# A change to a kernel

A Trainium2 kernel in raw Bass. Each change is traced through the code before it is run; then its result is given, and at the end why.

## The inputs

From the reference program:

~~~python
D_MODEL = 1024
BATCH = 1
SEQ = 512
DEPTH = 1
D_CONV = 1024
CONV_K = 31
D_RNN = 1280
LRU_HEADS = 16
LRU_BLOCK = D_RNN // LRU_HEADS
LRU_CONV_K = 4
LRU_C = 8.0
D_FF = ((int(math.ceil(8 * D_MODEL / 3)) + 255) // 256) * 256
IN_SPLITS = (2 * D_CONV, D_RNN, D_RNN, D_MODEL, D_MODEL)
D_IN = sum(IN_SPLITS)
EPS = 1e-6
D_FF_2 = 2816
N_MOD = 9
GLA_HEADS = 4
GLA_DK = D_MODEL // 2
GLA_DV = D_MODEL
GLA_HK = GLA_DK // GLA_HEADS
GLA_HV = GLA_DV // GLA_HEADS
GLA_RANK = 16
GLA_TAU = 16.0
GLA_CHUNK = 64
FOX_HEADS = 16
FOX_HD = D_MODEL // FOX_HEADS
FOX_W = FOX_HEADS * FOX_HD
Q_BLOCK = 128
SPLITS = (GLA_DK, GLA_DK, GLA_DV, GLA_RANK, GLA_DV, FOX_W, FOX_W, FOX_W, FOX_HEADS, D_MODEL, D_MODEL)
IN_COLS = 2 * GLA_DK + 2 * GLA_DV + GLA_RANK + 3 * FOX_W + FOX_HEADS + 2 * D_MODEL
_drawn_inputs = setup_inputs
def setup_inputs(seed=0):
    out = dict(first_inputs(seed))
    for name, value in second_inputs(seed + 1).items():
        if name != "x":
            out[name + "_2"] = value
    return out
def setup_inputs(seed=0):
    import zlib
    import numpy as np
    out = dict(_drawn_inputs(seed))
    spreads = {}
    factors = {'norm1_g': 4.742,
     'b_in': 2.683,
     'conv_dw_b': 10.443,
     'conv_ln_g': 28.54,
     'conv_ln_b': 29.64,
     'conv_b_out': 20.989,
     'lru_conv_b': 3.307,
     'lru_ba': 29.467,
     'lru_bx': 25.29,
     'norm2_g': 11.569,
     'norm_f_g': 2.668,
     'g_post_2': 3.064,
     'b_a_2': 4.912,
     'b_f_2': 52.408,
     'g_gla_2': 64.879,
     'w_pb_2': 4.3}
    for name, (base, spread) in spreads.items():
        noise = np.random.default_rng([zlib.crc32(name.encode()), seed]).standard_normal(out[name].shape)
        drawn = base * np.exp(spread * noise) if base else spread * noise
        out[name] = __import__('jax').numpy.asarray(drawn.astype(out[name].dtype))
    for name, factor in factors.items():
        out[name] = (out[name] * factor).astype(out[name].dtype)
    return out
~~~

## The kernel

This version passes the check below. Parts that the changes do not touch are left out, as marked.

~~~python
from contextlib import ExitStack
import concourse.bass as bass
from concourse import mybir
F32 = mybir.dt.float32
F32R = mybir.dt.float32r
I32 = mybir.dt.int32
U8 = mybir.dt.uint8
ACT = mybir.ActivationFunctionType
ALU = mybir.AluOpType
AX_X = mybir.AxisListType.X
ds = bass.ds
P = 128
T = 512
D = 1024
KD = D // P
# ... lines 16 to 21 left out
PAD, LPAD = TAPS - 1, LTAPS - 1
EPS = 1e-6
GLA_HEADS, GLA_V = 4, 256
# ... lines 25 to 29 left out
SOME = 4 * P
# ... lines 31 to 45 left out
    p, t, panels, tiles = plan["rv"]
    plan["gab"] = (p + 8, t + 4, panels, tiles)
    return plan, total
PER_TURN = {"rv": (16, 2), "gab": (16, 2)}
def per_turn(name):
    return PER_TURN.get(name, (8, 1))
PLAN, NPANELS = make_plan()
LIES = [("win", 0, 72, 0), ("gates0", 0, 10, 104), ("ga", 0, 16, 72), ("gates1", 0, 10, 122), ("gb", 0, 16, 88),
        ("lruo", 0, 20, 140), ("convo", 0, 8, 114), ("convo", 8, 8, 132)]
X_FINAL = 3 * KD
COLS = {}
NCOLS = 0
for _n, _c in [("norm1_g", 8), ("b_in", 52), ("conv_dw_w", TAPS * 8), ("conv_dw_b", 8), ("conv_ln_g", 8),
               ("conv_ln_b", 8), ("conv_b_out", 8), ("lru_conv_w", LTAPS * 10), ("lru_conv_b", 10),
               ("lru_ba", 10), ("lru_bx", 10), ("lru_lambda", 10), ("norm2_g", 8), ("norm_f_g", 8),
               ("c_2", 8), ("b_ada_2", 72), ("g_pre_2", 24), ("g_post_2", 24), ("b_a_2", 4), ("g_gla_2", 8),
               ("b_f_2", 1)]:
    COLS[_n] = (NCOLS, _c)
    NCOLS += _c
FILL_A = {n: 8 * i for i, n in enumerate(["h1", "u2", "hf1", "hf2", "hmix2", "ob", "hf3"])}
FILL_B = {}
_b = 0
for _n, _c in [("xb", 10), ("yb", 10), ("mix", 8), ("ffn1a", FA), ("ffn1b", FB), ("ffn2a", FA), ("ffn2b", FB), ("oa", 8),
               ("merged", 8), ("ffn3a", FA), ("ffn3b", FB)]:
    FILL_B[_n] = _b
# ... lines 71 to 79 stand in the diff
    GLA_EXP += [f"ef{_l}", f"es{_l}"]
GLA_EXP += ["eo", "ao"] + [f"sq{_n}" for _n in range(4)] + [f"on{_n}" for _n in range(4)]
GLA_MM = [f"m{_l}" for _l in range(8)] + ["o0", "o1", "pv0", "pv1"]
GLA_CP = ["ms"] + [f"c{_l}" for _l in range(8)] + ["ao"]
def build(nc, stream, ada, xT, cols_d, consts_d, masks_d, wa2_d, out, spill_ga, spill_gb, spill_rv):
    ctx = ExitStack()
    with ctx:
        def sb(name, shape, dt=F32):
            return ctx.enter_context(nc.sbuf_tensor(name, shape, dt))
        def sem(name):
            return ctx.enter_context(nc.semaphore(name))
        raw = sb("raw", [P, RING, SOME])
        whi = sb("whi", [P, SRING, SOME], F32R)
        wlo = sb("wlo", [P, SRING, SOME], F32R)
        a_hi = sb("a_hi", [P, KD, T], F32R)
        a_lo = sb("a_lo", [P, KD, T], F32R)
        b_hi = sb("b_hi", [P, FA, T], F32R)
        b_lo = sb("b_lo", [P, FA, T], F32R)
        U_ST, X_ST = PAD + T, LPAD + T
        XR0 = (KD + 1) * U_ST
        X0 = XR0 + (KR + 1) * X_ST
        S0 = X0 + KR * T
        G_END = S0 + 9 * T
        G = sb("G", [P, G_END])
        sq = sb("sq", [P, 2, T])
# ... lines 105 to 118 left out
        def col(name, k):
            at, n = COLS[name]
            return cols[:, at + k:at + k + 1] if isinstance(k, int) else cols[:, ds(k + at, 1)]
        def tiles(at, n):
            return G[:, at:at + n * T].rearrange("p (n t) -> p n t", t=T)
        X = tiles(X0, KD)
        U = G[:, 0:XR0].rearrange("p (n t) -> p n t", t=U_ST)
        XR = G[:, XR0:X0].rearrange("p (n t) -> p n t", t=X_ST)
# ... lines 127 to 138 left out
        VA = G[:, 12 * T:20 * T].rearrange("p (n t) -> p n t", t=D)
# ... lines 140 to 148 left out
        ONH = G[:, 0:8 * T].rearrange("p (h t e) -> p h t e", h=GLA_HEADS, e=GLA_V)
        R2 = G[:, B0:B0 + 8 * T].rearrange("p (n t) -> p n t", t=D)
        VB = VA
# ... lines 152 to 157 left out
        ROWS, FROWS = [slice(0, 64), slice(64, 128)], [slice(64, 96), slice(32, 64)]
# ... lines 159 to 165 left out
        bank = [ctx.enter_context(nc.psum_tensor(f"bank{i}", [P, T], F32)) for i in range(6)]
        pair = ctx.enter_context(nc.psum_tensor("bank6", [P, 2 * T], F32))
# ... lines 168 to 196 left out
        stage_out = [sem("stage_out0"), sem("stage_out1")]
        conv_done = sem("conv_done")
        centred = sem("centred")
        u_silu = sem("u_silu")
        ix_done = sem("ix_done")
        decay = sem("decay")
        var_ready = sem("var_ready")
        root = sem("root")
        lru_done = sem("lru_done")
        first_taps = sem("first_taps")
        lam_e, silc = sem("lam_e"), sem("silc")
        ada_landed = [sem(f"ada_landed{i}") for i in range(ADA_SLOTS)]
        ada_used = sem("ada_used")
        ada_psum = sem("ada_psum")
        out_done = sem("out_done")
        low_out = sem("low_out")
        la_psum, la_z, la_ln = sem("la_psum"), sem("la_z"), sem("la_ln")
        gla_in = sem("gla_in")
        gla_first, gla_exp_first = sem("gla_first"), sem("gla_exp_first")
        gla_exp = sem("gla_exp")
        gla_mm = sem("gla_mm")
        gla_cp = sem("gla_cp")
        fox_nf, fox_s, fox_m, fox_p, fox_t, fox_pt, fox_o, fox_out = (
            sem(f"fox_{n}") for n in ("nf", "s", "m", "p", "t", "pt", "o", "out"))
        ob_t = sem("ob_t")
        rows_out = [sem("rows_out0"), sem("rows_out1")]
        gate2 = sem("gate2")
        f_split, ld_f = sem("f_split"), sem("ld_f")
        ld_r, r_silu = sem("ld_r"), sem("r_silu")
        r_prod = sem("r_prod")
        oa_t = sem("oa_t")
        ld_v = sem("ld_v")
        class Steps:
            def __init__(self, eng, s):
                self.eng, self.s, self.n, self.i, self.per = eng, s, 0, None, 0
            def next(self, ins):
                self.n += 1
                ins.then_inc(self.s, 1)
                self.eng.wait_ge(self.s, self.n if self.i is None else self.i * self.per + self.n)
            def behind(self, ins):
                self.n += 1
                ins.then_inc(self.s, 1)
                self.eng.wait_ge(self.s, self.n - 1 if self.i is None else self.i * self.per + self.n - 1)
            def all(self):
                self.eng.wait_ge(self.s, self.n if self.i is None else self.i * self.per + self.n)
            def begin(self, i, per):
                self.i, self.per, self.at = i, per, self.n
            def end(self, turns):
                assert self.n - self.at == self.per, (self.n - self.at, self.per)
                self.n += self.per * (turns - 1)
                self.i = None
        def wait_used(eng, name, i, s):
            eng.wait_ge(used, i * per_turn(name)[0] + (PLAN[name][0] + s + 1 + SRING))
        def wait_evac(eng, name, i, j):
            t = PLAN[name][1] + j
            eng.wait_ge(evac[t % 4], i * per_turn(name)[1] + (t // 4 + 2))
        def bank_of(name, j):
# ... lines 254 to 258 left out
        def _(sp):
            def load(base, i, s, at=0):
                p = base + s
                sp.wait_ge(lo_done, i * 8 + (p + 1))
                src = stream[p + at] if isinstance(i, int) else stream[ds(i * 8 + (p + at), 1)].rearrange("a p c -> p (a c)")
                sp.dma_start(raw[:, p % RING, :], src).then_inc(raw_landed[p % RING], 16)
            def load_run(base, n, at=0):
                whole = n // 8 * 8 if n >= 16 else 0
                if whole:
                    with sp.Fori(0, whole // 8) as i:
                        for s in range(8):
                            load(base, i, s, at)
                for s in range(whole, n):
                    load(base + s, 0, 0, at)
# ... lines 273 to 297 left out
        def _(pool):
# ... lines 299 to 323 left out
            at = 0
            for norm, stage, K in (("n1", "win", 0), ("n2", "mix", KD), ("post1", "dn2b", FB), ("pre2", "qka", 0),
                                   ("post2", "wout", KD),
                                   ("pre3", "gu3a", 0), ("post3", "dn3b", FB)):
                if K:
                    for k in range(1, KD - 1):
                        to = min(PLAN[stage][0] + ((k + 1) * K - 1) // 4 + 1 + AHEAD, NPANELS)
                        low_run(at, to)
                        add_up(NORM[norm], k)
                        at = to
                else:
                    to = PLAN[stage][0] + (AHEAD if at else 0)
                    low_run(at, to)
                    if norm != "n1":
                        add_pairs(NORM[norm])
                    at = to
                if stage == "win":
                    for k, to in zip(range(1, KD - 1), (32, 42, 52, 62, PLAN["ga"][0] + 6, PLAN["gb"][0] - 5)):
                        low_run(at, to)
                        at = to
# ... lines 344 to 348 left out
            low_run(at, NPANELS)
        @block.scalar
        def _(act):
# ... lines 352 to 388 left out
            def gates_turn(name, i, begun=0):
                for pr in range(2):
# ... lines 391 to 393 left out
                    act.activation(SIL[:, pr, :], bank_of(name, 2 * pr)[:, :], ACT.Silu)\
# ... lines 395 to 426 left out
            act.activation(small[:, 7, 0:8], cols[:, COLS["c_2"][0]:COLS["c_2"][0] + 8], ACT.Silu).then_inc(silc, 1)
# ... lines 428 to 519 left out
                if j < 3:
                    tick("ga", 1, 5 + j, 1)
            lru_gates(1)
            lru_decay(1, (0, 1))
            tick("gb", 0, 0, 1)
            lru_decay(1, (2, 3))
            tick("gb", 0, 1, 1)
            lru_decay(1, (4,))
            tick("gb", 0, 2, 2)
            lru_root(1)
            tick("gb", 0, 4, 1)
            for j in range(4):
                second_gate(0, j)
                if j < 3:
                    tick("gb", 0, 5 + j, 1)
            tick("gb", 1, 0, 5)
            for j in range(4):
                second_gate(1, j)
                if j < 3:
                    tick("gb", 1, 5 + j, 1)
            for s in range(k_panels(KR, KD)):
                tick("lruo", 0, s, 1)
                if s == 1:
                    for j in range(2):
                        act.wait_ge(stage_out[j], 16 * KD // 2)
# ... lines 545 to 555 stand in the diff
                if m < KD:
                    tick("convo", 0, 2 * m)
                if m:
                    act.wait_ge(b_val, m)
                    act.activation(b_hi[:, m - 1, :], tmp[:, (m - 1) % 2, :], ACT.Copy).then_inc(b_hi_w, 1)
            for m in range(KD):
                tick("mix", 0, 2 * m)
                wait_evac(act, "mix", 0, m)
                square(NORM["n2"], m, X[:, m, :])
            round_a("hf1", 16, name="gu1a")
            ffn(1, NORM["nf"])
            round_a("hf2", 24, lambda k: mods[:, k:k + 1], "gu2a")
            ffn(2, NORM["post1"])
            for k in range(KD):
                act.wait_ge(x_ready, KD + k + 1)
                pair_square(k, X[:, k, :])
            round_a("hmix2", 32, lambda k: mods[:, 24 + k:25 + k], "qka")
            for t in range(8):
                wide_tick("qka", t // 4, t % 4, 4 if t == 0 else 0)
                wait_used(act, "qka", t // 4, 4 + t % 4)
                act.activation(QK[:, t % 4 * 2 + t // 4, :], bank_of("qka", t)[:, :], ACT.Copy,
                               scale=float(P) ** -0.5 if t < 4 else 1.0).then_inc(evac_of("qka", t), 1)
            act.dma_start(wa2, wa2_d).then_inc(ld_w2, 16)
            tick("low", 0, 0)
            wait_used(act, "low", 0, 1)
# ... lines 581 to 591 left out
            for i in range(2):
                for s in range(8):
                    tick("va", i, s, 1)
                    if i == 0 and s < GLA_HEADS:
                        act.wait_ge(la_psum, s + 1)
                        act.activation(LA[:, s, :], bank[4 + s][:, :], ACT.Identity, bias=col("b_a_2", s)).then_inc(la_z, 1)
                    if i == 0 and s == 4:
                        act.wait_ge(la_z, GLA_HEADS)
# ... lines 600 to 606 left out
                for t in range(4):
                    act.activation(VA[:, t, i * SOME:(i + 1) * SOME], bank_of("va", t)[:, :], ACT.Copy)\
# ... lines 609 to 622 left out
            with act.Fori(0, GLA_HEADS) as i:
                tick("rv", i, 0)
                def wait_in(what):
                    act.wait_ge(gla_in, i * len(GLA_IN) + (GLA_IN.index(what) + 2))
# ... lines 627 to 636 left out
                for label in GLA_EXP:
# ... lines 638 to 644 left out
                    elif kind == "eo":
                        keep_rows(4)
                        wait_in("do")
                        ins = act.activation(E2[0], E2[0], ACT.Exp, scale=1 / TAU)
                    elif kind == "ao":
                        keep_rows(5)
                        keep_rows(6)
                        tick("rv", i, 14)
                        wait_mm("o1")
                        ins = act.activation(AO[:, 3 * P:6 * P], bank[7][:, 0:3 * P], ACT.Copy)
                    else:
                        out_ps = bank[4 + arg // 2][:, arg % 2 * GLA_V:(arg % 2 + 1) * GLA_V]
                        if kind == "sq":
                            wait_mm(f"pv{arg // 2}")
                            ins = act.activation(ON[:, arg, :], out_ps, ACT.Square, accum_out=small[:, 5, arg:arg + 1])
                        else:
                            wait_in("y")
                            ins = act.activation(ONH[:, ds(i, 1), arg, :].rearrange("p a e -> p (a e)"), out_ps, ACT.Copy,
                                                 scale=small[:, 6, arg:arg + 1])
                    ins.then_inc(gla_exp, 1)
                    if kind == "ao":
                        first_exps(i + 1)
                        keep_rows(7)
                    if kind == "es":
                        if arg in (5, 6):
                            keep_rows(2 * arg - 10)
                            keep_rows(2 * arg - 9)
                        tick("rv", i, 2 * arg - 2)
            for j in range(2):
                act.wait_ge(rows_out[j], 16 * (4 * GLA_HEADS + 1))
            act.wait_ge(gla_first, (GLA_HEADS + 1) * len(GLA_FIRST))
            act.wait_ge(gla_exp_first, (GLA_HEADS + 1) * len(GLA_EXP_FIRST))
            for dst, at, landed in ((R2, 0, ld_r), (VB, 8, ld_v)):
                for g in range(2):
                    act.dma_start(dst[:, :, g * SOME:(g + 1) * SOME], spill_rv[:, at + 4 * g:at + 4 * g + 4, :])\
                       .then_inc(landed, 16)
            def keep_qk(j):
                wait_used(act, "qkb", 0, 2 * j + 1)
                to = (KH if j % 2 else QH)[j // 2 % 2]
                for e in range(2):
                    ins = act.activation(to[ROWS[e], e, :], bank_of("qkb", j)[ROWS[e], :], ACT.Copy,
                                         scale=1.0 if j % 2 else FOX_HD ** -0.5)
                ins.then_inc(evac_of("qkb", j), 1)
            def fox_exp(u):
                n = (u % 4 + 1) * P
                act.wait_ge(fox_m, u + 1)
                act.wait_ge(fox_t, u + 1)
                act.activation(PR[:, u % 2, 0:n], bank[6 + u % 2][:, 0:n], ACT.Exp,
                               bias=small[:, 6, u % 4:u % 4 + 1], accum_out=small[:, 5, u % 4:u % 4 + 1])\
# ... lines 694 to 708 stand in the diff
                    tick("qkb", 0, 5 + m // 2, 1)
                if m == 5:
                    keep_qk(2)
            for u in range(UNITS + 1):
                if 2 <= u < UNITS:
                    fox_exp(u)
                if u:
                    w = u - 1
                    n = (w % 4 + 1) * P
                    act.wait_ge(fox_t, w + 3)
                    act.wait_ge(fox_o, w + 1)
                    act.activation(PT[:, w % 2, 0:n], bank[4 + w % 2][:, 0:n], ACT.Copy).then_inc(fox_pt, 1)
                if u == 1:
                    keep_qk(3)
                if u < UNITS - 16:
                    if u % 2 == 0:
                        tick("qkb", 0, 8 + u // 2, 1)
                elif u < UNITS and u % 4 < 3:
                    v = u - (UNITS - 16)
                    tick("pa", 0, 3 * (v // 4) + v % 4, 1)
                if u > 8 and u % 8 in (1, 3) and u // 8 < 7:
                    keep_qk(2 * (u // 8 + 1) + u % 8 // 2)
            act.wait_ge(fox_o, UNITS + 2)
            act.dma_start(GA2[:, :, :], spill_rv[:, 2 * KD:3 * KD, :]).then_inc(ld_ga, 16)
            act.dma_start(GB2[:, 4:8, :], spill_rv[:, 3 * KD:3 * KD + 4, :]).then_inc(ld_gb, 16)
# ... lines 734 to 761 left out
        def _(pe):
# ... lines 763 to 857 left out
            def broadcast(n, src=small[:, 1, 0:4], dst=BCAST, warm=0):
                keep_warm(warm)
                pe.wait_ge(st_ready, n)
                for j in range(4):
                    mm = pe.matmul(dst[:, j * P:(j + 1) * P], src[:, j:j + 1].to_broadcast([P, P]), ident,
# ... lines 863 to 901 left out
            sum_pairs(0, "n1")
            broadcast(1, warm=8)
            keep_warm(10)
            wide_stage("win", OPA, opa, FILL_A["h1"], 9)
            def lru_gates(half):
                name = f"gates{half}"
                for o in range(10):
                    m = o // 2
                    ks = [k for k in (m - 1, m, m + 1) if 0 <= k < 5]
                    bank_free(name, 0, o)
                    pe.wait_ge(opb, FILL_B["xb"] + 5 * half + ks[-1] + 1)
                    panel(name, 0, o, [5 * half + k for k in ks], bank_of(name, o)[:, :], OPB, True, True,
                          q0=ks[0] - m + 1)
            lru_gates(0)
            for i in range(2):
                wide_turn("ga", i, OPA, opa, FILL_A["h1"])
            lru_gates(1)
            for i in range(2):
                wide_turn("gb", i, OPA, opa, FILL_A["h1"])
            def statistics(p):
                if p == 3:
                    pe.wait_ge(conv_added, KD - 2)
                    sum_tile(0, SQ_ACC, None)
                    pe.wait_ge(conv_done, KD)
                    sum_tile(KD - 1, U[:, KD - 1, PAD:U_ST], mean_summed)
# ... lines 927 to 936 stand in the diff
            for m in range(KD):
                tile8("convo", 0, m, OPA, opa, FILL_A["u2"], m == 0)
            for m in range(KD):
                tile8("mix", 0, m, OPB, opb, FILL_B["mix"], m == 0)
            sum_up(NORM["n2"])
            broadcast(4, warm=8)
            keep_warm(10)
            ffn(1, NORM["nf"], True, FILL_A["hf1"])
            broadcast(5, src=small[:, 5, 0:4], warm=18)
            broadcast(6, src=small[:, 4, 0:4], dst=bank[6])
            keep_warm(6)
            ffn(2, NORM["post1"], False, FILL_A["hf2"])
            broadcast(7, warm=8)
            keep_warm(26)
            sum_pairs(1, "pre2")
            broadcast(8, warm=8)
            keep_warm(10)
            def row_panel(name, i, k, ops):
                hi, lo = ops
                p = PLAN[name][0] + k
                pe.wait_ge(lo_done, i * per_turn(name)[0] + (p + 1 + RING))
                for j in range(4):
                    if k == 0:
                        bank_free(name, i, j)
                    c = slice(j * P, (j + 1) * P)
# ... lines 962 to 973 left out
            for h in range(GLA_HEADS):
# ... lines 975 to 979 left out
            pe.wait_ge(la_z, GLA_HEADS)
            with pe.Fori(0, GLA_HEADS) as i:
                def wait_in(what):
                    pe.wait_ge(gla_in, i * len(GLA_IN) + (GLA_IN.index(what) + 2))
# ... lines 984 to 991 left out
                def wait_exp(what):
                    pe.wait_ge(gla_exp, i * len(GLA_EXP) + (GLA_EXP.index(what) + 2))
# ... lines 994 to 1027 left out
                        mm = pe.matmul(out_ps, a, VA[:, j, ds(i * GLA_V, GLA_V)], start=j == 0, stop=j == t)
                    if t % 2:
                        mm.then_inc(gla_mm, 1)
            def scores(u):
                h, t = u // 4, u % 4
                n = (t + 1) * P
                q, k = QH[h // 2 % 2][:, h % 2, :], KH[h // 2 % 2][:, h % 2, :]
                s_ps = bank[6 + u % 2][:, 0:n]
                pe.wait_ge(fox_p, u + 1)
                if t == 0:
                    pe.wait_ge(fox_nf, h + 1)
                    wait_evac(pe, "qkb", 0, h // 2 * 2)
                    wait_evac(pe, "qkb", 0, h // 2 * 2 + 1)
                pe.matmul(s_ps, q[:, t * P:(t + 1) * P], k[:, 0:n], start=True, stop=True).then_inc(fox_s, 1)
            def qk_half(q):
                j, k = q // 4, 2 * (q % 4)
                if k == 0:
                    bank_free("qkb", 0, j)
                panel("qkb", 0, q // 2, (k, k + 1), bank_of("qkb", j)[:, :], OPA, k == 0, k == 6, q0=k % 4,
                      done=q % 2 == 1)
            def pa_panel(p):
                if p % 2 == 0:
                    bank_free("pa", 0, p // 2)
                half = p % 2
                panel("pa", 0, p, range(4 * half, 4 * half + 4), bank_of("pa", p // 2)[:, :], OPB, half == 0, half == 1)
# ... lines 1053 to 1070 stand in the diff
            for u in range(UNITS):
                h, t = u // 4, u % 4
                pe.wait_ge(fox_p, u + 3)
                if u < 2:
                    pe.wait_ge(b_val, 2 * KD - 1 + u)
                pe.wait_ge(fox_out, u + 1)
                for j in range(t + 1):
                    c = slice(j * P, (j + 1) * P)
                    mm = pe.transpose(bank[4 + u % 2][:, c], PR[:, u % 2, c], ident)
                mm.then_inc(fox_t, 1)
                if u < UNITS - 2:
                    scores(u + 2)
                if u < UNITS - 16:
                    qk_half(16 + u)
                elif u % 4 < 3:
                    if u == UNITS - 16:
                        pe.wait_ge(opb, FILL_B["oa"] + KD)
                    pa_panel(3 * ((u - (UNITS - 16)) // 4) + u % 4)
                pe.wait_ge(fox_pt, u + 3)
                for j in range(t + 1):
                    mm = pe.matmul(bank[4 + u % 2][:, 0:FOX_HD], PT[:, u % 2, j * P:(j + 1) * P],
                                   VB[:, j, h * FOX_HD:(h + 1) * FOX_HD], start=j == 0, stop=j == t)
                mm.then_inc(fox_o, 1)
            pe.wait_ge(fox_out, UNITS + 2)
            for m in range(KD):
# ... lines 1096 to 1114 left out
        def _(dve):
# ... lines 1116 to 1122 left out
            def rsqrt(value, n, scale, out=None):
# ... lines 1124 to 1132 left out
                ins = dve.scalar_tensor_tensor(out=y, in0=a, scalar=1.875, in1=y, op0=ALU.add, op1=ALU.mult)
# ... lines 1134 to 1143 left out
            def lo_a(fill, k, shift=None):
                dve.wait_ge(a_hi_w, FILL_A[fill] + k + 1)
                if shift is None:
                    ins = dve.tensor_tensor(a_lo[:, k, :], tmp[:, k % 2, :], a_hi[:, k, :].bitcast(F32), ALU.subtract)
                else:
                    ins = dve.scalar_tensor_tensor(out=a_lo[:, k, :], in0=tmp[:, k % 2, :], scalar=shift(k),
# ... lines 1150 to 1161 left out
            def ada_block(i, mod0, s):
# ... lines 1163 to 1167 left out
                else:
                    ins = dve.scalar_tensor_tensor(out=ADA_SUM if s == 7 else ADA_ACC, in0=ADA[:, slot, :], scalar=c,
# ... lines 1170 to 1172 left out
            def gate_pair(name, i, pr, at):
                wait_evac(dve, name, i, 2 * pr)
                wait_used(dve, name, i, 5 + 2 * pr)
                dve.wait_ge(opb, i * 2 + (at + pr - 1))
                dve.tensor_tensor(tmp[:, pr, :], SIL[:, pr, :], bank_of(name, 2 * pr + 1)[:, :], ALU.mult)\
                   .then_inc(evac_of(name, 2 * pr + 1), 1)
                dve.wait_ge(b_hi_w, i * 2 + (at + pr + 1))
# ... lines 1180 to 1192 left out
            def ffn(n, with_ada):
                for half, K in (("a", FA), ("b", FB)):
# ... lines 1195 to 1197 left out
                    at = FILL_B[f"ffn{n}{half}"]
                    mod0 = 0 if half == "a" else 6
                    if ada_turns:
# ... lines 1201 to 1204 left out
                        def ada_turn(i, first):
                            for s in range(6):
                                ada_block(i, mod0, s)
                            gate_pair(name, i, 0, at)
# ... lines 1209 to 1212 left out
                            gate_pair(name, i, 1, at)
# ... lines 1214 to 1219 left out
                    if turns > ada_turns:
                        with dve.Fori(ada_turns, turns) as i:
                            for pr in range(2):
                                gate_pair(name, i, pr, at)
                    filled["b"] = at + K
# ... lines 1225 to 1278 left out
            def conv_taps(m, lo, hi):
                dst = U[:, m, PAD:U_ST]
                even, odd = conv_banks(m)
                for k in range(lo, hi):
# ... lines 1283 to 1292 left out
                    else:
                        ins = dve.scalar_tensor_tensor(out=tmp[:, 0, :] if k == TAPS - 2 else acc, in0=src, scalar=wk,
                                                       in1=acc, op0=ALU.mult, op1=ALU.add)
                    own.behind(ins)
                    if k == TAPS - 1:
                        own.all()
                        dve.tensor_tensor(dst, even, tmp[:, 0, :], ALU.add).then_inc(conv_done, 1)
# ... lines 1300 to 1313 left out
            def lru_conv(m):
                wait_evac(dve, "win", 0, 16 + m)
                dst, acc = XR[:, m, LPAD:X_ST], bank[4 + m % 2][:, :]
                for k in range(LTAPS):
# ... lines 1318 to 1320 left out
                    else:
                        ins = dve.scalar_tensor_tensor(out=dst if k == LTAPS - 1 else acc, in0=src,
# ... lines 1323 to 1325 left out
                dve.tensor_copy(b_hi[:, m, :], dst).then_inc(b_hi_w, 1)
                dve.wait_ge(b_hi_w, m + 1)
                dve.tensor_tensor(b_lo[:, m, :], dst, b_hi[:, m, :].bitcast(F32), ALU.subtract).then_inc(opb, 1)
# ... lines 1329 to 1441 left out
            def residual(b):
                for k in range(KD + 1):
                    if k < KD:
                        ins = dve.scalar_tensor_tensor(out=Y[:, k, :], in0=Y[:, k, :], scalar=derived[:, 3 + b, k:k + 1],
# ... lines 1446 to 1467 left out
            for s, n in ((gla_exp, 1), (gla_mm, 1), (rows_out[0], 16), (rows_out[1], 16)):
                dve.memset(small[:, 4, 0:1], 0.0).then_inc(s, n)
                dve.wait_ge(s, n)
            for h in range(GLA_HEADS):
# ... lines 1472 to 1482 left out
            for e in range(2):
                at = FROWS[e].start
                own.next(dve.tensor_tensor(small[FROWS[e], 7, :], ident[FROWS[e], at:at + 16], ident[FROWS[e], at + 16:at + 32],
                                           ALU.add))
            def begin_head(i):
                for n, ins in enumerate((
# ... lines 1489 to 1491 left out
                        lambda: below(1))):
# ... lines 1493 to 1496 left out
            def below(l):
                m = P >> l
                b = blocks(BC, l)
                return dve.tensor_tensor(blocks(E2[l % 2], l), b, b[:, :, m - 1:m].to_broadcast([P, T // (2 * m), 2 * m]),
                                         ALU.subtract)
            begin_head(0)
            with dve.Fori(0, GLA_HEADS) as i:
                made, copied = [0], [0]
                def give(label, ins):
                    assert GLA_IN[made[0]] == label, (GLA_IN[made[0]], label)
                    made[0] += 1
                    ins.then_inc(gla_in, 1)
                    dve.wait_ge(gla_in, i * len(GLA_IN) + (made[0] + 1))
                def copy(label, ins):
                    assert GLA_CP[copied[0]] == label, (GLA_CP[copied[0]], label)
                    copied[0] += 1
                    ins.then_inc(gla_cp, 1)
                    dve.wait_ge(gla_cp, i * len(GLA_CP) + (copied[0] + 1))
                def wait_exp(what):
                    dve.wait_ge(gla_exp, i * len(GLA_EXP) + (GLA_EXP.index(what) + 2))
                def wait_mm(what):
                    dve.wait_ge(gla_mm, i * len(GLA_MM) + (GLA_MM.index(what) + 2))
                q_h = QK[:, ds(i * 2, 1), :].rearrange("p a t -> p (a t)")
                k_h = QK[:, ds(i * 2 + 1, 1), :].rearrange("p a t -> p (a t)")
                def level(l):
                    wait_mm(f"m{l}")
                    dve.memset(small[:, 4, 1:2], 0.0)
                    copy(f"c{l}", dve.copy_predicated(
                        AD.rearrange("p (c t) -> p c t", t=P),
# ... lines 1526 to 1533 stand in the diff
                        dve.wait_ge(gla_exp_first, i * len(GLA_EXP_FIRST) + 2)
                    else:
                        wait_exp(f"ef{l}")
                    give(f"k{l}", dve.tensor_tensor(blocks(KQ, l)[:, :, 0:m], blocks(k_h, l)[:, :, 0:m],
                                                    blocks(E2[l % 2], l)[:, :, 0:m], ALU.mult))
                    if l == 1:
                        dve.wait_ge(gla_exp_first, i * len(GLA_EXP_FIRST) + 3)
                    else:
# ... lines 1542 to 1547 stand in the diff
                        b = BC.rearrange("p (n m) -> p n m", m=P)
                        give("do", dve.tensor_tensor(E2[0].rearrange("p (n m) -> p n m", m=P),
                                                     b[:, :, P - 1:P].to_broadcast([P, 4, P]), b, ALU.subtract))
                    if l < 7:
                        level(l)
                for n, (at, c) in enumerate(((0, 1), (3, 2), (5, 3))):
                    give(f"x{n}", dve.tensor_tensor(QX[:, at * P:(at + 1) * P], q_h[:, c * P:(c + 1) * P],
                                                    EB[:, c * P:(c + 1) * P], ALU.mult))
                for n, (at, src, c) in enumerate(((4, 5, 2), (1, 3, 1), (2, 4, 1))):
                    give(f"x{n + 3}", dve.tensor_scalar(QX[:, at * P:(at + 1) * P], QX[:, src * P:(src + 1) * P],
                                                        EB[:, (c + 1) * P - 1:(c + 1) * P], None, ALU.mult))
                wait_exp("eo")
                wait_mm("m7")
                give("kd", dve.tensor_tensor(KQ[:, 0:3 * P], k_h[:, 0:3 * P], E2[0][:, 0:3 * P], ALU.mult))
                level(7)
                begin_head(i + 1)
                wait_mm("o0")
                copy("ao", dve.tensor_copy(AO[:, 0:3 * P], bank[6][:, 0:3 * P]))
                wait_exp("sq3")
                own.begin(i, RSQRT_STEPS)
                rsqrt(small[:, 5, 0:4], 4, 1.0 / GLA_V)
                own.end(GLA_HEADS)
                give("y", dve.tensor_copy(small[:, 6, 0:4], small[:, 1, 0:4]))
                assert made[0] == len(GLA_IN) and copied[0] == len(GLA_CP)
            def forget_sums(h):
                if h >= 4:
                    dve.wait_ge(fox_s, 4 * (h - 3))
                rows = FROWS[h % 2]
                dve.tensor_scalar(KH[h // 2 % 2][rows, h % 2, :], FHL[rows, :].bitcast(F32),
                                  small[rows, 7, h:h + 1], None, ALU.mult).then_inc(fox_nf, 1)
            def beside_heads(pair):
                q, k = QH[pair], KH[pair]
                for e in range(2):
                    empty = slice(96, 128) if e == 0 else slice(0, 32)
                    dve.memset(q[FROWS[e], e, :], 1.0)
                    dve.memset(q[empty, e, :], 0.0)
                    dve.memset(k[empty, e, :], 0.0)
            def maximum(u):
                t = u % 4
                s_ps = bank[6 + u % 2]
                dve.wait_ge(fox_s, u + 1)
                own.next(dve.tensor_tensor(s_ps[:, t * P:(t + 1) * P], s_ps[:, t * P:(t + 1) * P], tri, ALU.add))
                dve.tensor_reduce(small[:, 6, t:t + 1], s_ps[:, 0:(t + 1) * P], AX_X, ALU.max, negate=True)\
                   .then_inc(fox_m, 1)
            def keep_pa(m):
                wait_used(dve, "pa", 0, 2 * m + 1)
                dve.tensor_copy(pa_out(m), bank_of("pa", m)[:, :]).then_inc(evac_of("pa", m), 1)
# ... lines 1595 to 1611 stand in the diff
                if m < KD:
                    dve.wait_ge(oa_t, m + 1)
                    if m >= 2:
                        dve.wait_ge(opb, FILL_B["oa"] + m - 1)
                    dve.tensor_scalar(tmp[:, m % 2, :], bank[4 + m % 2][:, :], col("g_gla_2", m), None, ALU.mult)\
                       .then_inc(b_val, 1)
                if m:
# ... lines 1619 to 1629 stand in the diff
                own.next(dve.reciprocal(small[:, 1, u % 2:u % 2 + 1], small[:, 5, t:t + 1]))
                dve.tensor_scalar(OB[:, t, h * FOX_HD:(h + 1) * FOX_HD], bank[4 + u % 2][:, 0:FOX_HD],
                                  small[:, 1, u % 2:u % 2 + 1], None, ALU.mult).then_inc(fox_out, 1)
                if u in beside:
                    keep_pa(beside.index(u))
            for m in range(KD):
                dve.wait_ge(a_hi_w, FILL_A["ob"] + m + 1)
                dve.tensor_tensor(a_lo[:, m, :], bank[6 + m % 2][:, :], a_hi[:, m, :].bitcast(F32), ALU.subtract)\
                   .then_inc(opa, 1)
                if m == 4:
                    keep_pa(6)
            keep_pa(7)
            for m in range(KD + 1):
                if m < KD:
                    dve.wait_ge(gate2, 2 * m + 2)
                    wait_evac(dve, "pa", 0, m)
                    own.next(dve.tensor_tensor(GA2[:, m, :], pa_out(m), GA2[:, m, :], ALU.mult))
                    wait_used(dve, "pb", 0, 2 * m + 1)
                    dve.wait_ge(opb, FILL_B["merged"] + m - 1)
                    dve.tensor_tensor(tmp[:, m % 2, :], bank_of("pb", m)[:, :], gb2(m), ALU.mult)\
                       .then_inc(evac_of("pb", m), 1)
                    wait_evac(dve, "pb", 0, m)
                    dve.tensor_tensor(tmp[:, m % 2, :], tmp[:, m % 2, :], GA2[:, m, :], ALU.add).then_inc(b_val, 1)
                if m:
                    dve.wait_ge(b_hi_w, FILL_B["merged"] + m)
# ... lines 1655 to 1664 left out
def lay_panels(w):
# ... lines 1666 to 1670 left out
    return t.reshape(-1, 4, P, P).transpose(0, 2, 1, 3).reshape(-1, P, SOME)
def lay_rows(w):
    K, N = w.shape
    return w.reshape(K // P, P, N // SOME, SOME).transpose(2, 0, 1, 3).reshape(-1, P, SOME)
def lay_wide(w):
    p = lay_panels(w)
    return p.reshape(-1, 4, 2, P, SOME).transpose(0, 2, 1, 3, 4).reshape(-1, P, SOME)
# ... lines 1678 to 1681 left out
def turns(a, b):
    import numpy as np
    return np.stack([a.reshape(-1, 8, P, SOME), b.reshape(-1, 8, P, SOME)], 1).reshape(-1, P, SOME)
def lay_gates(wa, wx, half):
    import numpy as np
    out = []
    for m in range(5 * half, 5 * half + 5):
        for w in (wa, wx):
# ... lines 1690 to 1696 left out
            out.append(blocks.transpose(1, 0, 2).reshape(P, SOME))
    return np.stack(out)
def kernel(**inputs):
# ... lines 1700 to 1716 left out
    at = np.cumsum([0, 512, 512, 1024, 16, 1024, 1024, 1024, 1024, 16, 1024, 1024])
    q_a, k_a, v_a, a_low, r_a, q_b, k_b, v_b, f_b, gate_a, gate_b = (w2[:, at[i]:at[i + 1]] for i in range(11))
# ... lines 1719 to 1763 left out
~~~

## The check

Each version is built for the chip and then run in the instruction-level simulator with its race detector on. The run must end, and the outputs must be finite and agree with the reference within bounds. A version can fail by a data race, a semaphore race, a deadlock, NaN or inf, wrong values, a read of memory that it has not written, or a refusal by the build. The simulator fills memory that was never written with NaN and refuses most reads of bytes that still belong to an earlier tile. The race detector takes semaphore waits and drains, with what follows from them, as order. Queue order serves between TensorE's matmuls and transposes, except in the row-tile case below; on another engine it does not order a compute instruction's write after an earlier compute instruction's read, whatever the distance. It also counts as data races, when nothing orders them, two engines on one PSUM bank and 32-partition quadrant, reads included; two matmuls from different row tiles of one tiling mode into one bank and quadrant; and two Pool instructions in which different Q7 cores both read or both write the same 16 partitions, the cores being counted from each operand's start partition. A wait on an engine's compute instruction covers its earlier compute instructions. Most reads of SBUF or PSUM bytes last written under another tensor's name are refused, padding included.

## Change 1, to the kernel above

~~~diff
--- before.py
+++ after.py
@@ -71,9 +71,9 @@
     _b += _c
 NORM = {n: i for i, n in enumerate(["n1", "ln", "n2", "nf", "post1", "pre2", "post2", "pre3", "post3"])}
 GLA_FIRST, GLA_EXP_FIRST = ["bc", "kc", "d1"], ["eb", "ef1", "es1"]
-GLA_IN = ["d2"]
+GLA_IN = []
 for _l in range(1, 8):
-    GLA_IN += [f"k{_l}", f"q{_l}"] + ([f"d{_l + 2}"] if _l < 6 else ["do"] if _l == 6 else [])
+    GLA_IN += [f"k{_l}", f"q{_l}"] + (["d2"] if _l == 1 else []) + ([f"d{_l + 2}"] if _l < 6 else ["do"] if _l == 6 else [])
 GLA_IN += [f"x{_n}" for _n in range(6)] + ["kd", "y"]
 GLA_EXP = []
 for _l in range(2, 8):
@@ -545,11 +545,11 @@
                     act.wait_ge(opb, FILL_B["yb"] + KR)
                     act.dma_start(GA[:, :, :], spill_ga).then_inc(ld_ga, 16)
                     act.dma_start(X[:, :, :], xT).then_inc(ld_x2, 16)
-                if s == 6:
-                    for k in range(KD):
+                if 6 <= s < 10:
+                    for k in (2 * s - 12, 2 * s - 11):
                         act.wait_ge(centred, k + 1)
                         square(NORM["ln"], k, U[:, k, PAD:U_ST])
-                for k in {10: (0,), 11: (1,), 12: (2, 3), 13: (4,), 14: (5, 6), 15: (7,)}.get(s, ()):
+                for k in {11: (0,), 12: (1,), 13: (2, 3), 14: (4,), 15: (5,), 16: (6, 7)}.get(s, ()):
                     act.wait_ge(a_val, 8 + k + 1)
                     act.activation(tmp[:, k % 2, :], tmp[:, k % 2, :], ACT.Silu, bias=col("conv_ln_b", k)).then_inc(u_silu, 1)
             for m in range(KD + 1):
@@ -694,15 +694,20 @@
                    .then_inc(fox_p, 1)
             for j in range(2):
                 tick("qkb", 0, 2 * j)
-                keep_qk(j)
-            act.wait_ge(ld_r, 32)
-            for t in range(4):
-                act.activation(R2[:, t, :], R2[:, t, :], ACT.Silu).then_inc(r_silu, 1)
+                if j == 0:
+                    keep_qk(0)
+                act.wait_ge(ld_r, 16 * (j + 1))
+                for t in range(4):
+                    v = R2[:, t, j * SOME:(j + 1) * SOME]
+                    act.activation(v, v, ACT.Silu).then_inc(r_silu, 1)
+                if j == 0:
+                    keep_qk(1)
             tick("qkb", 0, 4, 1)
-            act.wait_ge(r_prod, 2 * GLA_HEADS)
-            fox_exp(0)
-            fox_exp(1)
             for m in range(KD):
+                if m == 2:
+                    act.wait_ge(r_prod, 2 * GLA_HEADS)
+                    fox_exp(0)
+                    fox_exp(1)
                 act.wait_ge(b_val, KD + m + 1)
                 act.activation(b_hi[:, m, :], tmp[:, m % 2, :], ACT.Copy).then_inc(b_hi_w, 1)
                 if m % 2 and m < 7:
@@ -927,10 +932,10 @@
                 if p == 4:
                     pe.wait_ge(ix_done, KR)
                     broadcast(2)
-                if p == 7:
-                    for k in range(KD):
+                if 6 <= p < 10:
+                    for k in (2 * p - 12, 2 * p - 11):
                         sum_square(NORM["ln"], k)
-                if p == 8:
+                if p == 10:
                     broadcast(3)
             for m in range(KD):
                 tile_packed("lruo", m, KR, OPB, opb, FILL_B["yb"], statistics)
@@ -1053,18 +1058,20 @@
             for j in range(2):
                 tile8("qkb", 0, j, OPA, opa, fill, False)
             pe.wait_ge(gla_exp, GLA_HEADS * len(GLA_EXP) + 1)
-            scores(0)
-            scores(1)
             qk_half(8)
             qk_half(9)
-            pe.wait_ge(r_prod, 2 * GLA_HEADS)
             for m in range(KD):
+                if m % 4 == 0:
+                    pe.wait_ge(r_prod, m + 4)
                 if m >= 2:
                     pe.wait_ge(b_val, KD + m - 1)
                 for t in range(4):
                     mm = pe.transpose(bank[4 + m % 2][:, t * P:(t + 1) * P],
                                       ONH[:, m // 2, t, m % 2 * P:(m % 2 + 1) * P], ident)
                 mm.then_inc(oa_t, 1)
+                if m == 1:
+                    scores(0)
+                    scores(1)
                 if m < 6:
                     qk_half(10 + m)
             pe.wait_ge(ld_v, 32)
@@ -1526,8 +1533,6 @@
                         masks[:, l:l + 1, :].to_broadcast([P, 4, P]),
                         bank[6 + l % 2][:, :].rearrange("p (c t) -> p c t", t=P)))
                 copy("ms", dve.memset(AD, 0.0))
-                level(0)
-                give("d2", below(2))
                 for l in range(1, 8):
                     m = P >> l
                     if l == 1:
@@ -1542,6 +1547,9 @@
                         wait_exp(f"es{l}")
                     give(f"q{l}", dve.tensor_tensor(blocks(KQ, l)[:, :, m:], blocks(q_h, l)[:, :, m:],
                                                     blocks(E2[l % 2], l)[:, :, m:], ALU.mult))
+                    if l == 1:
+                        level(0)
+                        give("d2", below(2))
                     if l < 6:
                         give(f"d{l + 2}", below(l + 2))
                     elif l == 6:
@@ -1595,17 +1603,13 @@
             beside_heads(0)
             dve.wait_ge(ld_f, 48)
             forget_sums(0)
-            for t in range(4):
-                dve.wait_ge(r_silu, t + 1)
-                dve.wait_ge(gla_exp, GLA_HEADS * len(GLA_EXP) + 1)
-                for g in range(2):
+            dve.wait_ge(gla_exp, GLA_HEADS * len(GLA_EXP) + 1)
+            for g in range(2):
+                for t in range(4):
+                    dve.wait_ge(r_silu, 4 * g + t + 1)
                     v = ONH[:, 2 * g:2 * g + 2, t, :]
                     dve.tensor_tensor(v, v, R2[:, t, g * SOME:(g + 1) * SOME].rearrange("p (h e) -> p h e", h=2), ALU.mult)\
                        .then_inc(r_prod, 1)
-            dve.wait_ge(r_prod, 2 * GLA_HEADS)
-            beside_heads(1)
-            maximum(0)
-            maximum(1)
             for j in range(2):
                 dve.wait_ge(rows_out[j], 16 * (4 * GLA_HEADS + 1))
             for m in range(KD + 1):
@@ -1619,11 +1623,17 @@
                     dve.wait_ge(b_hi_w, FILL_B["oa"] + m)
                     dve.tensor_tensor(b_lo[:, m - 1, :], tmp[:, (m - 1) % 2, :], b_hi[:, m - 1, :].bitcast(F32),
                                       ALU.subtract).then_inc(opb, 1)
+                if m == 1:
+                    maximum(0)
+                    maximum(1)
             beside = [UNITS - 16 + u for u in (1, 4, 6, 9, 12, 14)]
             for u in range(UNITS):
                 h, t = u // 4, u % 4
                 if u < UNITS - 2:
                     maximum(u + 2)
+                if u == 1:
+                    dve.wait_ge(r_prod, 2 * GLA_HEADS)
+                    beside_heads(1)
                 if t == 0 and h < FOX_HEADS - 1:
                     forget_sums(h + 1)
                 dve.wait_ge(fox_o, u + 3)
~~~

### Trace

1. The diff, hunk by hunk.
 - GLA_IN: label `d2` moves from first place to just after `q1`; the length is unchanged.
 - ACT, `lruo`: the eight `square(NORM["ln"], ...)` calls spread over s = 6..9 (`centred`, `sq`), and the Silu schedule moves to s = 11..16 (`a_val`, `tmp`, `u_silu`).
 - ACT, `qkb`: `ld_r` is waited at 16 and then 32, R2 is handled in column halves, `r_silu` goes from 4 to 8 increments, `keep_qk(1)` moves into the j = 0 trip, and `fox_exp(0)` and `fox_exp(1)` move to m = 2.
 - PE: `sum_square` spreads over p = 6..9, and `broadcast(3)` moves to p = 10.
 - PE: `scores(0)` and `scores(1)` move behind the m = 1 transposes, and the `r_prod` wait becomes 4 at m = 0 and 8 at m = 4.
 - DVE: `level(0)` and `d2` move behind `q1`.
 - DVE: the r products run g outer and t inner; `maximum(0)` and `maximum(1)` move to m = 1; `beside_heads(1)` moves to u = 1.

2. Is GLA_IN consistent with the calls? At l = 1 the calls run k1, q1, level(0), d2, d3. The list reads `k1, q1, d2, d3, k2, q2, d4`. At l = 6 it is k6, q6, do; at l = 7 k7, q7. The assertion in `give` holds, and other engines take their values through `GLA_IN.index(what) + 2`, so they follow.

3. `d2` writes E2[0]. One earlier reader is `kd` of the head before, which `give` waited for; `level(0)`, just in front of `d2`, waits for m0. `d3` writes E2[1] behind `q1`, also waited for. Both are ordered.

4. `k1` now writes KQ before `wait_mm("m0")`. Could the preceding head's matmuls still be reading kd in KQ? DVE passed `wait_exp("sq3")` at the end of that head. ACT issues its sq steps behind `wait_mm(f"pv{arg // 2}")`, and pv1 stands behind o0 and o1 in GLA_MM. Those reads are finished. The operands of m0 itself are in lines left out. However, `begin_head(i + 1)` already ran before `wait_mm("o0")` in the passing code, which fits a KQ written only by the k, q and kd steps. Closed as far as printed.

5. The `sq` ring: ACT at s = 6 squares k = 0, 1; at s = 9, k = 6, 7. PE sums the same pairs at p = 6 and p = 9. ACT's tick for panel s precedes its squares, so PE can reach panel s. The totals remain eight squares and eight sums. `broadcast(3)` at p = 10 comes before ACT's first Silu at s = 11, whose `a_val` depends on it. Tile 4 of `lruo` starts at quad 40, hence panel 10, and needs a freed bank. Whether DVE frees it before the statistics stands in lines left out, so no fault is shown there.

6. ACT, first trip of the `qkb` loop. R2 is loaded by two DMAs issued one after the other:
 `for g in range(2): act.dma_start(dst[:, :, g * SOME:(g + 1) * SOME], ...).then_inc(landed, 16)`
 For the first pair `landed` is `ld_r` for both g. Columns 0:512 give 16 and columns 512:1024 give 16, on one semaphore, with no wait between them.

7. The old code waited for `ld_r` at 32, a value reached only when all increments of both transfers are in. The new code waits for `16 * (j + 1)`: 16 at j = 0, then Silu over `R2[:, t, 0:SOME]`. Can 16 be reached without the g = 0 transfer being complete? The Trainium skill's page on DMA says that a transfer's increment comes from up to 16 SDMA engines which finish independently, and that completion is not FIFO per issuing engine. With two transfers in flight on one semaphore, the later one's early completions can fill the count. For example, 12 increments from g = 0 and 4 from g = 1 make 16 while four engines of g = 0 still owe data.

8. Does anything else order g = 0 before that read? Between the issue and the wait stand `tick("qkb", 0, 0)` and `keep_qk(0)`, with waits on `used` and the panel machinery. None concerns R2, `ld_r` or `spill_rv`. The `rows_out` waits stand before the loads and order the spill's writes, not the loads' completion. The `ld_v` loads use another semaphore. Nothing separates the two loads, so the wait at 16 can be met by differing sets of increments, and the Silu may read and overwrite R2 bytes still arriving. At j = 1 the wait at 32 is sound, but the g = 0 half has been consumed by then.

9. `keep_qk(1)` now runs in trip j = 0, before `tick("qkb", 0, 2)`, and waits on panel 3 through `wait_used(act, "qkb", 0, 3)`. Does that lock ACT? It would if tick rounded exactly panels 0 and 1. But Pool runs `low_run` to `PLAN[stage][0] + AHEAD` before `add_pairs`, on whose sums the stage's operand appears to rest; this suggests rounding runs ahead of the named panel. The body of tick is left out, so this remains possible and unproved. It also comes after the `ld_r` wait at 16.

10. r products: DVE waits `4 * g + t + 1`, that is 1..4 for g = 0 and 5..8 for g = 1, matching ACT's order of j then t. PE waits for `r_prod` at 4 before heads 0 and 1 (m = 0..3) and 8 before m = 4. The four increments for g = 0 come first on DVE, so the halves agree.

11. Scores: PE issues scores(0) and scores(1) after the m = 1 transposes. DVE runs the maxima at m = 1, after the multiply of tile 1. ACT runs fox_exp(0) and fox_exp(1) at m = 2, after b_hi tiles 0 and 1. DVE at m = 1 needs `b_hi_w` for tile 0, which ACT gives before that point. PE at m = 2 needs `b_val` of tile 0. No cycle is visible. `beside_heads(1)` at u = 1 waits for `r_prod` at 8 and precedes the use of pair 1 at h = 2, and `keep_qk(2)` writes only the ROWS rows.

12. Weighing: the certain fault in the printed lines is the partial wait on `ld_r`, shared by two unordered DMAs. It exists on every schedule, and it precedes the doubtful `keep_qk(1)` wait in ACT's own order. The possible stall in step 9 and the unseen bank order in step 5 rank below it. The forecast is a semaphore race at `act.wait_ge(ld_r, 16 * (j + 1))` with j = 0, with the R2 read as its consequence.

Verdict before the run: it fails with a semaphore race (chance of passing: 6 in 100).

### Result

The version failed with a semaphore race.

~~~text
SemaphoreRace: Activation (I-3840) waits for semaphore $186 ld_r >= 16, which can be met by Activation (I-3826) (incremented it to 16) and also by Activation (I-3827) (incremented it to 32): on hardware the wait may pass after either.
~~~

## Trying a fix

Steps 6 to 8 found this fault: I-3826 and I-3827 are the two R2 loads, and the message's wait for 16 is the j = 0 wait on `ld_r`. Each column half needs its own semaphore, which also keeps both loads in flight; `ld_v` is waited only at its full 32.

~~~diff
--- before.py
+++ after.py
@@ -223,5 +223,5 @@
         gate2 = sem("gate2")
         f_split, ld_f = sem("f_split"), sem("ld_f")
-        ld_r, r_silu = sem("ld_r"), sem("r_silu")
+        ld_r, r_silu = [sem("ld_r0"), sem("ld_r1")], sem("r_silu")
         r_prod = sem("r_prod")
         oa_t = sem("oa_t")
@@ -675,8 +675,8 @@
             act.wait_ge(gla_first, (GLA_HEADS + 1) * len(GLA_FIRST))
             act.wait_ge(gla_exp_first, (GLA_HEADS + 1) * len(GLA_EXP_FIRST))
-            for dst, at, landed in ((R2, 0, ld_r), (VB, 8, ld_v)):
+            for dst, at, landed in ((R2, 0, ld_r), (VB, 8, (ld_v, ld_v))):
                 for g in range(2):
                     act.dma_start(dst[:, :, g * SOME:(g + 1) * SOME], spill_rv[:, at + 4 * g:at + 4 * g + 4, :])\
-                       .then_inc(landed, 16)
+                       .then_inc(landed[g], 16)
             def keep_qk(j):
                 wait_used(act, "qkb", 0, 2 * j + 1)
@@ -697,5 +697,5 @@
                 if j == 0:
                     keep_qk(0)
-                act.wait_ge(ld_r, 16 * (j + 1))
+                act.wait_ge(ld_r[j], 16)
                 for t in range(4):
                     v = R2[:, t, j * SOME:(j + 1) * SOME]
~~~

Each wait for 16 now counts exactly one transfer, the one whose columns the following Silu reads, so no other increment can meet it. One semaphore more is needed; `ld_r` had number 186 of 256, which leaves room. A left-out use of `ld_r` would break, though none is apparent. The early `keep_qk(1)` and the moved `broadcast(3)` could still hide a deadlock; the Pool's lead of `AHEAD` panels speaks against the first. A pass is likely. Chance of passing: 82 in 100.

The patched version passed the check.

The run confirms the patch: the race on `ld_r` is gone and no second fault showed. It was not run on a chip. The patch cures the fault and adds no wait; it gives up nothing of the change and takes one more semaphore. That no other use of `ld_r` exists, and that the Pool's lead makes the early `keep_qk(1)` safe, were guesses at left-out lines. The pass shows that the build met no broken use and the check no stall; it does not show that the Pool's lead is the reason. No other place needs mending in the printed lines.

## Why change 1 failed

The rule that decides the case is in the Trainium skill's DMA page: a transfer's 16 increments come from engines that finish independently, and two transfers in flight on one semaphore can fill a count between them. Before the change `act.wait_ge(ld_r, 32)` protected these lines, since it needed every increment of both loads.

By that page a chip could go wrong too: Silu could read stale R2 columns, and arriving data could overwrite its result.

The trace in hindsight. The forecast was right. Steps 6 to 8 decided it, with the right pair of loads and the right wait. Step 4 rested on left-out matmul operands, step 5 on a left-out bank order, and step 9 on the unseen body of `tick`. The patched version keeps the early KQ write of step 4, the spread statistics of step 5 and the early `keep_qk(1)` of step 9, and it passed, so the check met no fault there.

To carry over. When a wait on a DMA semaphore asks for only a part of the total, check whether an increment it does not count can come early. The wait is safe if that increment is ordered after the wait or after the increments that the wait counts; otherwise the count does not show which transfer has landed.
